# A change to a kernel

A Trainium2 kernel in raw Bass. Each change is traced through the code before it is run; then its result is given, and at the end why.

## The inputs

From the reference program:

~~~python
D_MODEL = 2048
BATCH = 1
SEQ = 256
DEPTH = 1
HEAD_DIM = 128
N_HEADS = 4
BRANCH_WIDTH = N_HEADS * HEAD_DIM
N_BRANCHES = 4
DIFF_DIM = HEAD_DIM // 2
IDX_HEADS = 16
IDX_DIM = 64
TOPK_MAX = 256
DILATED_CONFIGS = ((128, 1), (512, 4), (2048, 16))
N_BUCKETS = 32
MAX_DISTANCE = 2048
BLOCK_Q = 128
RMS_EPS = 1e-6
N_BIAS_HEADS = 3 * N_HEADS
QKV_COLS = 3 * BRANCH_WIDTH
IN_SIZES = (N_BRANCHES * BRANCH_WIDTH, N_BRANCHES * D_MODEL, QKV_COLS, IDX_HEADS * IDX_DIM,
            IDX_DIM, IDX_HEADS, QKV_COLS, N_HEADS, QKV_COLS, QKV_COLS)
IN_OFFSETS = tuple(int(o) for o in np.cumsum(IN_SIZES)[:-1])
N_IN = int(sum(IN_SIZES))
MIX_WIDTH = D_MODEL
GROUP_WIDTH = MIX_WIDTH // 4
N_HEADS_PER_MIXER = GROUP_WIDTH // HEAD_DIM
CHUNK = 128
SHORT_CONV = 3
CONFORMER_CONV = 31
POOL_WINDOWS = (2, 4, 8, 16)
POOL_GROUP = GROUP_WIDTH // len(POOL_WINDOWS)
D_FF = ((8 * D_MODEL // 3 + 255) // 256) * 256
PLE_DIM = 256
EPS = 1e-6
A_COLS = 2 * GROUP_WIDTH
def setup_inputs(seed=0):
    out = dict(first_inputs(seed))
    for name, value in second_inputs(seed + 1).items():
        if name != "x":
            out[name + "_2"] = value
    return out
def setup_inputs(seed=0):
    import zlib
    import numpy as np
    out = dict(_drawn_inputs(seed))
    spreads = {}
    factors = {'diff_lk1': 5.892,
     'diff_lq2': 6.225,
     'diff_subln_w': 3.534,
     'sgu_ln_g_2': 6.134,
     'sgu_ln_b_2': 33.152,
     'sgu_b_2': 4.474,
     'cf_conv_b_2': 5.005,
     'cf_ln_g_2': 3.726,
     'cf_ln_b_2': 8.0,
     'norm_ple_g_2': 34.9,
     'pool_scale_2': 3.158,
     'norm_ffn_g_2': 3.449}
    for name, (base, spread) in spreads.items():
        noise = np.random.default_rng([zlib.crc32(name.encode()), seed]).standard_normal(out[name].shape)
        drawn = base * np.exp(spread * noise) if base else spread * noise
        out[name] = jnp.asarray(drawn.astype(out[name].dtype))
    for name, factor in factors.items():
        out[name] = (out[name] * factor).astype(out[name].dtype)
    return out
~~~

## The kernel

This version passes the check below. Parts that the changes do not touch are left out, as marked.

~~~python
from contextlib import ExitStack
import numpy as np
import concourse.bass as bass
from concourse import mybir
F32 = mybir.dt.float32
F32R = mybir.dt.float32r
I32 = mybir.dt.int32
ACT = mybir.ActivationFunctionType
ALU = mybir.AluOpType
AX = mybir.AxisListType
NEG = -1.0e30
TAKEN = -3.0e38
EPS = 1e-6
R, MORE_R = 5, 6
# ... lines 15 to 20 left out
WIDE, NARROW = slice(0, 256), slice(256, 384)
# ... lines 22 to 28 left out
def flat(ap):
    return ap.rearrange("p a b -> p (a b)")
def c4(ap):
    return ap.rearrange("p (c t) -> p c t", c=4)
class Group:
    def __init__(self, number, name, kind, W, cols, parts, first):
        self.number, self.name, self.kind, self.W, self.cols, self.parts = number, name, kind, W, cols, parts
        self.first, self.last = first, first + len(parts) - 1
# ... lines 37 to 39 left out
        self.freed = self.crossed = 0
# ... lines 41 to 52 left out
def plan(A):
    groups, units = [], []
    def group(name, kind, W, cols, parts):
        g = Group(len(groups), name, kind, W, cols, parts, len(units))
# ... lines 57 to 64 left out
    for i, base in enumerate((10240, 12880, 14420, 15956)):
# ... lines 66 to 73 left out
    def mixed(name, W, cols, banks):
        g = Group(len(groups), name, "S", W, cols, STEPS, len(units))
# ... lines 76 to 109 left out
    def down(js, turn):
# ... lines 111 to 115 left out
        for f in range(4):
            g = Group(len(groups), ("down", 4 * turn + f), "N", A["w_down_2"][0], 512 * f,
# ... lines 118 to 128 left out
    for j in range(1, 10):
        gate_up(j)
        down((j - 1,), j - 1)
    gate_up(10)
    down((9, 10), LAST_TURN)
# ... lines 134 to 139 left out
    freed, crossed = {True: 0, False: 0}, 0
    for g in groups:
        freed[g.by_act] += g.kind != "S"
        g.freed = freed[g.by_act]
# ... lines 144 to 149 left out
def fills(units):
    def first(name):
        return min(u for u, (g, _) in enumerate(units) if g.name == name)
    def behind(name):
        return max(u for u, (g, _) in enumerate(units) if g.name == name) + 1
# ... lines 155 to 161 left out
    landed = [0] * (R + MORE_R)
    places, loads = {}, []
    def take(u, key, until, W=None, k0=0, nk=4, pieces=()):
# ... lines 165 to 169 left out
        after, slot = free.pop(0)
        if W is not None and len(loads) >= 2:
            landed[slot] += 16 * len(pieces)
        places[key] = (slot, after, landed[slot])
# ... lines 174 to 176 left out
    for u, (g, i) in enumerate(units):
        if g.kind == "S":
            if i:
                continue
            for role in FILLED_EARLY if g.name[0] == "gs" else FILLED:
                until = u + STEPS.index("e" if role == "b" else role)
                if role in SOURCE:
                    n, k0 = SOURCE[role]
                    take(u, (g.name, role), until, g.W[n], k0, 4, [(g.cols[n], 512)])
# ... lines 186 to 189 left out
        pieces = [(g.cols, g.width)] if isinstance(g.cols, int) else [(c, 256) for c in g.cols or ()]
# ... lines 191 to 194 left out
def build_hybrid(nc, A, C, out, scratch):
    with ExitStack() as ctx:
# ... lines 197 to 206 left out
        with ExitStack() as here:
            in_X = sb("squares in X", [128, 4, 2, 1024], F32, here)
        XHL = sb("XHL", [128, 16, 2, 256], F32R)
        XH, XL = XHL[:, :, 0, :], XHL[:, :, 1, :]
# ... lines 211 to 274 left out
        with ExitStack() as p2:
            sb("below X", [128, 8192], F32, p2)
            X = sb("X", [128, 2, 2048], F32, p2)
# ... lines 278 to 293 left out
        with ExitStack() as p4:
            S1B = sb("S1B", [128, 512], F32, p4)
            SU3 = sb("SU3", [128, 512], F32, p4)
            CG = sb("CG", [128, 1024], F32, p4)
            THF = sb("THF", [128, 1024], F32, p4)
            HB = sb("HB", [128, 2, 512], F32, p4)
# ... lines 300 to 305 left out
        CG1, CG2 = CG[:, 0:512], CG[:, 512:1024]
# ... lines 307 to 352 left out
        bank_act, bank_dve, crossed = sem("bank_act"), sem("bank_dve"), sem("crossed")
# ... lines 354 to 370 left out
        flip_turned, flip_high, flip_low = sem("flip_turned"), sem("flip_high"), sem("flip_low")
# ... lines 372 to 386 left out
        ffn_scales, p_landed, p_turned, ph_made, pt_made = [sem(n) for n in (
            "ffn_scales", "p_landed", "p_turned", "ph_made", "pt_made")]
# ... lines 389 to 403 left out
            role = STEPS[i]
            return places[g.name, "b" if role == "e" else role]
        def block_of(j):
            return j % 2
        def turned(n):
            return n + 1 - sum(m < n for m in MOVES)
        def area_read(n):
            return max(m for m in range(n) if m not in MOVES) + 1
        def squared(n):
            return 2 * MOVES.index(n) + 2
        def landed_square(n):
            i = MOVES.index(n)
            return squares_moved[i % 2], 256 * (i // 2 + 1)
        def by_squares(x):
            return x.rearrange("p (r k t c) -> p r k t c", r=4, k=4, t=2)
        def turning(b):
# ... lines 420 to 425 stand in the diff
            return x.rearrange("p k (t q c) -> p (k t) q c", t=2, q=4)
        def order(g):
            return g.name[1] + (GATES if g.name[0] == "S" else 0)
        def copied(g, n):
            return sum_copied, 4 * order(g) + {"P1": 1, "P5": 2, "U2": 3, "U3": 4}[n]
        def opened(m, n):
            return gate_made, 2 * m + {"t1": 1, "t0": 2}[n]
        def second_gate(m):
            return up_made, m + 1
        def gates(m, n):
            return gates_ready, 3 * m + {"N2": 1, "N1 t1": 2, "N1 t0": 3}[n]
        def gate(j, n):
            return gate_made, 2 * GATES + 3 * j + {"t1": 1, "t0": 2, "gated": 3}[n]
        def up(j, n):
            return up_made, GATES + 3 * j + {"t0": 1, "t1": 2, "hidden": 3}[n]
        def added(b, f):
            return branch_added, 4 * b - 4 + f + 1
        def freed(name):
            return named[name].freed
        def done(name):
            return named[name].last + 1
        def bank(g):
            return psA[:, g.pair, :] if g.pair < 2 else psB[:, 0, :]
        def quarter(g, name):
            n = g.banks[name]
            c = slice(512 * (n % 2), 512 * (n % 2) + 512)
            return psB[:, 0, c] if n >= 4 else psA[:, n // 2, c]
        def sums(g):
            ps = bank(g).rearrange("p (c a t) -> p c a t", c=2, a=2)
            return ps[:, :, 0, :], ps[:, :, 1, :]
        def halves(g):
            name, n = g.name
# ... lines 458 to 464 stand in the diff
        ATTEND = {s + i: (b, i) for b, s, n in ((0, 32, 6), (1, 43, 6), (2, 59, 11), (3, 75, 6)) for i in range(n)}
        OUT, MIXERS, OUT2 = [named[n].first for n in (("out", 0), ("cf", 0), ("out2", 0))]
        EARLY = (MIXERS + 26, MIXERS + 29, MIXERS + 30)
        ATTENDED = {38: 0, 49: 1, 72: 2, 81: 3}
        MOVEDA = {42: 0, 53: 1, 76: 2}
        LAST_GATES = named["gs", GATES - 1].first
        MERGE = {OUT: 2, OUT + 1: 3}
        MOVEDM = {LAST_GATES + 8: 0, LAST_GATES + 9: 1}
        TURN1 = {OUT + 6 + 4 * f: f for f in (2, 3)}
# ... lines 474 to 480 stand in the diff
        ENDED = {g.last + 1: g for g in groups if g.kind == "S"}
        GATE_SUMS = named["gate", 2].first
        SUMS = OUT2 + 10
        FORMS_LOW = {GATE_SUMS + 1: 1, SUMS + 1: 2}
        P_TURN = named["down", LAST_DOWN].first + 3
        PLE = named["ple", 0].first
        TAPS = [(j, c) for j in range(31) for c in range(2)]
        CONV = {MIXERS + 7 + 9 * h + i: (h, TAPS[2 + CHUNK * i if i else 0:2 + CHUNK * i + CHUNK]) for h in range(2) for i in range(9)}
        LAST = ((0, 0, 512), (1, 0, 256), (1, 256, 256))
        LASTP = (bank(groups[-1])[:, 0:512], bank(groups[-1])[:, 512:768], psB[:, 1, 0:256])
        KINDS = ("dsa", "fox", "diff", "dil")
        JOB0, HEAD0 = (0, 4, 8, 16), (0, 4, 8, 12)
        def jobs(b):
            return [(h, c) for h in range(4) for c in range(2)] if b == 2 else [(h, 0) for h in range(4)]
        def turn_of(b, i):
            if b == 2:
# ... lines 497 to 506 left out
        def cols(f):
            return X[:, :, 512 * f:512 * f + 512]
        def scale_cols(gcol, f):
            return [VC[:, gcol + 4 * f + k:gcol + 4 * f + k + 1] for k in range(4)]
        outv = out[0].rearrange("(t p) n -> p t n", p=128)
        xv = A["x"][0].rearrange("(t p) n -> p t n", p=128)
        def sync_program(e):
            def input_half(c):
                for t in range(2):
                    s = slice(1024 * c, 1024 * c + 1024)
# ... lines 517 to 533 left out
            for t in range(2):
                for f in (3, 2):
                    fs = slice(512 * f, 512 * f + 512)
# ... lines 537 to 539 left out
        def gpsimd_program(e):
# ... lines 541 to 555 left out
            def move(n, squares, dst):
                to = dst.rearrange("p (q n) -> p q n", q=4)
                e.wait_ge(squares_turned, squared(n))
                for q in range(4):
                    for r in range(4):
                        e.dma_start(to[32 * r:32 * r + 32, q, :],
                                    squares[32 * q:32 * q + 32, r, :, :, :]).then_inc(landed_square(n)[0], 16)
            def move_x(first, f):
                move(first + f, by_squares(spare(f)[:, 0, :]), spare(f)[:, 1, :])
# ... lines 565 to 586 left out
            for b in range(3):
                move(b, turning(b), flat(YN[:, :, :]))
            for f in range(2):
                move(MERGED + f, turning(f), M[f])
            e.wait_ge(flip_turned, turned(MERGED + 3))
            e.wait_ge(flip_low, MERGED + 2)
            for f in range(4):
                e.dma_start(cols(f), xv[:, :, 512 * f:512 * f + 512]).then_inc(xr_landed[f], 16)
                if f == 0:
                    e.dma_start(FW[:, :], rows(A["final_norm_w"], 2048)).then_inc(fw_landed, 16)
            for f in range(2):
                move_x(FIRST, f)
            e.wait_ge(unit_done, done(("out", 3)))
            e.wait_ge(srd_made, 1)
            e.dma_start(LG[:, 0, :], rows(A["sgu_ln_g_2"], 512)).then_inc(mixers_landed, 16)
            e.dma_start(LG[:, 1, :], rows(A["sgu_ln_b_2"], 512)).then_inc(mixers_landed, 16)
            e.dma_start(BS[:, :], rows(A["sgu_b_2"], 512)).then_inc(mixers_landed, 16)
            e.dma_start(PW[:, :, :], A["pool_w_2"][0].rearrange("g c d -> c g d")).then_inc(mixers_landed, 16)
            for r in range(4):
                e.dma_start(B[32 * r:32 * r + 32, 1, 0:512].rearrange("p (m c) -> p m c", m=16),
                            A["sgu_w_2"][0][:, :, 32 * r:32 * r + 32].rearrange("h (q i) s -> i (h q) s", i=32)
                            ).then_inc(mixers_landed, 16)
            move_x(SECOND, 0)
            e.wait_ge(unit_done, done(("out2", 3)))
            for r in range(4):
                for k in range(2):
                    c = 128 * k + 32 * r
                    e.dma_start(PP[32 * r:32 * r + 32, k, :].rearrange("p (m c) -> p m c", m=8),
                                A["p_2"][0, 0][:, c:c + 32].rearrange("(m i) c -> i m c", i=32)).then_inc(p_landed, 16)
# ... lines 616 to 621 stand in the diff
            def three(dst, A2, B2, first, last):
                e.matmul(dst, A2[0], B2[0], start=first, stop=False, skip_group_check=True)
                e.matmul(dst, A2[0], B2[1], start=False, stop=False, skip_group_check=True)
                return e.matmul(dst, A2[1], B2[0], start=False, stop=last, skip_group_check=True)
            def operand(name, kb):
                if name in ("branch", "out", "out2", "down"):
                    return YH[kb // 4][:, kb % 4, :], YL[kb // 4][:, kb % 4, :]
                if name == "proj":
                    return PH[:, kb, :], PL[:, kb, :]
                return XH[:, kb, :], XL[:, kb, :]
            def await_operand(g, i):
                name, n = g.name
                if name == "narrow" or g.kind == "T2":
                    e.wait_ge(xl_made, 2 * i + 2)
                elif name in ("qi", "z", "v", "q", "k", "gate"):
                    e.wait_ge(xl_made, i + 1)
                elif name == "branch":
                    e.wait_ge(flip_low, n // 4 + 1)
                elif name == "out":
                    e.wait_ge(flip_low, MERGED + i + 1)
                elif name in ("cf", "v2", "u2", "zd", "scc", "sch", "bg"):
                    e.wait_ge(flip_low, FIRST + i + 1)
                elif name == "out2":
                    e.wait_ge(mix_low, i + 1)
                elif name == "down":
                    e.wait_ge(flip_low, HIDDEN + n // 4 + i + 1)
                elif name == "proj":
                    e.wait_ge(pt_made, 1)
                else:
                    e.wait_ge(flip_low, THIRD + i + 1)
# ... lines 652 to 660 left out
            def bank_free(g):
# ... lines 662 to 677 left out
                if name == "down" and n == 0:
                    e.wait_ge(*up(0, "t0"))
                    e.wait_ge(*gate(1, "t1"))
                elif name == "down" and n == 1:
                    e.wait_ge(*up(1, "t0"))
                elif name == "down" and n == 2:
                    e.wait_ge(bank_dve, freed(("down", 0)))
                elif name == "down" and n == 3:
                    e.wait_ge(*gate(1, "t0"))
                    e.wait_ge(*up(1, "t1"))
                elif name == "down" and n < LAST_DOWN:
                    turn, f = divmod(n, 4)
                    if f == 0:
                        e.wait_ge(bank_dve, freed(("down", n - 1)))
# ... lines 692 to 697 left out
                    else:
                        e.wait_ge(bank_dve, freed(("down", n - 3)))
                elif name == "down" and n == LAST_DOWN:
                    e.wait_ge(bank_dve, freed(("down", n - 1)))
                elif name == "down" and n == LAST_DOWN + 1:
# ... lines 703 to 707 left out
            def gates_free(m, name):
# ... lines 709 to 716 left out
                elif name == "D" and m == 0:
                    e.wait_ge(flip_low, 4)
                elif name == "D":
                    e.wait_ge(bank_dve, freed(("branch", 2 * m + 2)))
            def mixed_free(j, name):
                if name == "A":
                    if j == 0:
                        e.wait_ge(flip_low, SECOND + 1)
# ... lines 725 to 727 left out
                    else:
                        e.wait_ge(bank_dve, freed(("down", 4 * (j - 2) + 1)))
                elif name == "D" and j == 1:
                    e.wait_ge(*gate(0, "t0"))
                elif name == "D" and j:
                    e.wait_ge(bank_dve, freed(("down", 4 * (j - 2) + 2)))
# ... lines 734 to 738 left out
            def mixed(u):
# ... lines 740 to 745 left out
                t0, t1 = slice(0, 128), slice(128, 256)
                def product(name, AH, AL, first, last):
                    dst = quarter(g, name)
                    for k in range(4):
                        c = slice(512 * k, 512 * k + 512)
                        x = three(dst, (AH[:, k, :], AL[:, k, :]), (hh[:, c], ll[:, c]), first and k == 0, last and k == 3)
                    return x
                def block(name, kb, t, first=False, last=False):
                    return product(name, XH[:, kb:kb + 4, t], XL[:, kb:kb + 4, t], first, last)
# ... lines 755 to 765 left out
                elif role == "p2":
                    if j == 0 and not early:
                        e.wait_ge(flip_low, SECOND + 3)
# ... lines 769 to 775 left out
                elif role == "p3":
                    if j == 0 and not early:
                        e.wait_ge(flip_low, SECOND + 4)
# ... lines 779 to 798 left out
            def unit(u):
# ... lines 800 to 812 left out
                if g.kind == "T2":
                    places = [(c, kb, slice(256 * j + 128 * c, 256 * j + 128 * c + 128), ps[:, 512 * c:512 * c + 512])
                              for j, (_, kb) in enumerate(part) for c in range(2)]
                    for n, (c, kb, s, both) in enumerate(places):
                        e.matmul(both, hh[:, s], XHL[:, kb, :, :].rearrange("p a t -> p (a t)"), start=i == 0 and n < 2,
                                 stop=False, skip_group_check=True)
                    e.wait_ge(lo_made, u + 1)
                    for n, (c, kb, s, both) in enumerate(places):
                        x = e.matmul(both[:, 256:512], ll[:, s], XH[:, kb, :], start=False,
# ... lines 822 to 824 left out
                for j, (_, kb) in enumerate(part):
                    first = i == 0 and j == 0
                    last = i == len(g.parts) - 1 and j == len(part) - 1
                    AH, AL = operand(g.name[0], kb)
                    if u < 2:
                        piece_made(u, j)
                    if g.kind == "narrow":
                        c = slice(84 * j, 84 * j + 84)
                        x = three(ps[0:84, 0:256], (hh[:, c], ll[:, c]), (AH, AL), first, last)
                    elif g.kind == "N":
                        c = slice(512 * j, 512 * j + 512)
                        for t in range(2):
                            s = slice(128 * t, 128 * t + 128)
                            x = three(ps[:, 512 * t:512 * t + 512], (AH[:, s], AL[:, s]), (hh[:, c], ll[:, c]), first, last)
                    else:
                        for c in range(4):
                            s = slice(512 * j + 128 * c, 512 * j + 128 * c + 128)
# ... lines 842 to 844 left out
            def last_group():
# ... lines 846 to 848 left out
                def part(i, m):
                    t, c0, n = LAST[m]
                    u, s = g.first + i, slice(128 * t, 128 * t + 128)
                    hh, ll = hi[u % H], lo[place(u)[0]]
                    e.wait_ge(lo_made, u + 1)
                    e.wait_ge(flip_low, THIRD + i + 1)
                    for j, (_, kb) in enumerate(g.parts[i]):
                        c = slice(512 * j + c0, 512 * j + c0 + n)
                        x = three(LASTP[m], (XH[:, kb, s], XL[:, kb, s]), (hh[:, c], ll[:, c]),
                                  i == 0 and j == 0, i == 3 and j == 3)
                    return x
                e.wait_ge(flip_low, THIRD + 4)
# ... lines 861 to 866 left out
            def flip(src, pair):
# ... lines 868 to 871 left out
                x.then_inc(flip_turned, 1)
# ... lines 873 to 899 left out
            def index_heads(n):
# ... lines 901 to 907 left out
                for b in range(2):
                    for i in range(2):
                        s = slice(64 * i, 64 * i + 64)
                        e.matmul(L4[2 * b + i][:, 0:256], QI[s, 2 * n + b, 128:256], KI[s, :], start=True, stop=True)
                    for i in range(2):
                        s = slice(64 * i, 64 * i + 64)
# ... lines 914 to 931 left out
            def attend(b, i):
                h = value_of(b, i)
                if h is not None:
                    n, hs = HEAD0[b] + h, slice(128 * h, 128 * h + 128)
# ... lines 936 to 961 left out
                if b == 2 and i < 8 and i % 2 == 0:
# ... lines 963 to 968 left out
                    for c in range(2):
                        s = slice(64 * c, 64 * c + 64)
                        e.matmul(L[c][:, 0:256], QT[s, h, 128:256], KT[s, h, :], start=True, stop=True)
                    for c in range(2):
                        s = slice(64 * c, 64 * c + 64)
# ... lines 974 to 994 left out
            def merge(f):
                src = M[f].rearrange("p (t n) -> p t n", t=2)
                e.wait_ge(*added(3, f))
                e.wait_ge(flip_low, area_read(MERGED + f))
                flip(lambda t, k: src[:, t, 128 * k:128 * k + 128], 1)
            def turn_h(n, f):
                e.wait_ge(flip_low, area_read(n))
                flip(lambda t, k: X[:, t, 512 * f + 128 * k:512 * f + 128 * k + 128], 1)
            def spatial():
# ... lines 1004 to 1006 left out
                e.wait_ge(flip_low, FIRST + 4)
# ... lines 1008 to 1016 left out
            def side(u):
# ... lines 1018 to 1042 left out
                if u in TURN1:
                    e.wait_ge(h_made, TURN1[u] + 1)
                    turn_h(FIRST + TURN1[u], TURN1[u])
# ... lines 1046 to 1053 left out
                if u == MIXERS + 28:
                    ps, w4 = c4(psB[:, 1, :]), c4(B[:, 3, :])
                    e.wait_ge(pool_ready, 1)
                    e.wait_ge(mixers_landed, 8 * 16)
                    e.wait_ge(sgu_made, 1)
                    for g in range(4):
                        x = e.matmul(ps[:, g, :], PW[:, g, :], w4[:, g, :], start=True, stop=True)
                    x.then_inc(pool_dotted, 1)
                if u == MIXERS + 28:
                    e.wait_ge(cv_squared, 1)
                    channel_sum(psB[:, 0, 512:768], CB, channels_summed)
                if u in TURN2:
                    e.wait_ge(bank_dve, freed(("out2", TURN2[u])))
                    turn_h(SECOND + TURN2[u], TURN2[u])
                if u in TURNH:
                    j = TURNH[u]
# ... lines 1070 to 1079 stand in the diff
            e.wait_ge(id_landed, 16)
            turn_x(0, 0)
            e.wait_ge(vn_landed, 16)
            e.transpose(psB[:, 1, 1008:1024], VN[:, :], ID[0:16, 0:16]).then_inc(nw_turned, 1)
            turn_x(0, 1)
            turn_x(1, 0)
            turn_x(1, 1)
            for u in range(n_units - 4):
                side(u)
                unit(u)
                if u == MIXERS + 23:
                    spatial()
            last_group()
        def scalar_program(e):
            steps = [0]
            def finish(x):
# ... lines 1096 to 1098 left out
            def split(u):
                g, i = units[u]
                m = UNIT if g.kind == "S" else g.width * len(g.parts[i])
                slot, _, landed = place(u)
                if g.kind == "S" and STEPS[i] in FORMS:
                    e.wait_ge(form_made, 4 * order(g) + FORMS[STEPS[i]])
                else:
                    e.wait_ge(raw_landed[slot], landed)
# ... lines 1107 to 1109 left out
            def first_split(u, ks):
                for k in ks:
                    s = slice(512 * k, 512 * k + 512)
                    e.wait_ge(first_landed[u][k], 16)
                    e.activation(hi[u][:, s], raw[u][:, s], ACT.Copy).then_inc(first_high if k < 3 else hi_made, 1)
            def high(n, dst, pair, scale):
                ps = c4(psB[:, pair, :])
                e.wait_ge(flip_turned, turned(n))
                if n in (FIRST + 2, FIRST + 3, SECOND + 3):
                    e.wait_ge(flip_low, {FIRST + 2: FIRST + 2, FIRST + 3: FIRST + 1, SECOND + 3: SECOND + 1}[n])
                if isinstance(scale, float):
                    e.activation(dst, ps, ACT.Copy, scale=scale).then_inc(flip_high, 1)
                else:
                    for k in range(4):
                        x = e.activation(dst[:, k, :], ps[:, k, :], ACT.Copy, scale=scale[k])
                    x.then_inc(flip_high, 1)
            def high_moved(n, dst, src, scale):
                e.wait_ge(*landed_square(n))
                if isinstance(scale, list):
                    for k in range(4):
                        x = e.activation(dst[:, k, :].rearrange("p (t q c) -> p t q c", t=2, q=4),
                                         src.rearrange("p (q k t c) -> p k t q c", q=4, k=4, t=2)[:, k, :, :, :],
                                         ACT.Copy, scale=scale[k])
                    x.then_inc(flip_high, 1)
                    return
                e.activation(ordered(dst), moved(src), ACT.Copy, scale=scale).then_inc(flip_high, 1)
            def squares(f, src, dst, made):
                fs = slice(512 * f, 512 * f + 512)
                if f:
                    e.wait_ge(made, f)
                finish(e.activation(JK, src[:, 0, fs], ACT.Square, accum_out=dst[:, f:f + 1]))
                e.activation(JK, src[:, 1, fs], ACT.Square, accum_out=dst[:, 4 + f:5 + f]).then_inc(made, 1)
            def input_squares(half):
                for t in range(2):
                    n = 2 * half + t
                    e.wait_ge(x_landed[2 * t + half], 16)
                    if n:
                        e.wait_ge(squares_made, n)
                    e.activation(flat(YN[:, :, :]), X0[:, t, 1024 * half:1024 * half + 1024], ACT.Square,
                                 accum_out=ssp[:, 2 * t + half:2 * t + half + 1]).then_inc(squares_made, 1)
            def turn_x(f, ks=range(4)):
                for k in ks:
# ... lines 1152 to 1154 left out
                    e.activation(XH[:, c, :], quads[f][:, k, :], ACT.Copy, scale=NW[:, c:c + 1]).then_inc(xh_made, 1)
            def attend(b, i, u):
                h = value_of(b, i)
                if h is not None and b == 2:
                    hs = slice(128 * h, 128 * h + 128)
                    e.wait_ge(values_dotted, HEAD0[b] + h + 1)
                    if h == 0:
                        e.wait_ge(flip_low, 2)
# ... lines 1163 to 1206 left out
            def side(u):
# ... lines 1208 to 1251 left out
                if u in MOVEDA:
# ... lines 1253 to 1255 left out
                    high_moved(b, YH[b], flat(YN[:, :, :]), SUB if b == 2 else 0.5)
                if u in ATTENDED and ATTENDED[u] == 3:
                    high(3, YH[3], 0, 0.5)
                if u in MOVEDM:
                    f = MOVEDM[u]
                    high_moved(MERGED + f, YH[f], M[f], 0.5)
                if u in MERGE:
                    f = MERGE[u]
                    high(MERGED + f, YH[f], 1, 0.5)
                if u in MOVEDX:
                    first, f, g = MOVEDX[u]
                    high_moved(first + f, XH[:, 4 * f:4 * f + 4, :], spare(f)[:, 1, :], scale_cols(g, f))
                if u in TURN1:
                    f = TURN1[u]
                    high(FIRST + f, XH[:, 4 * f:4 * f + 4, :], 1, scale_cols(16, f))
# ... lines 1271 to 1273 left out
                if u in (MIXERS + 6, MIXERS + 15):
                    h = (u - MIXERS - 6) // 9
                    cs = slice(2 * h, 2 * h + 2)
# ... lines 1277 to 1316 left out
                    for c in range(4):
                        x = e.activation(CA[:, c, :], CA[:, c, :], ACT.Identity, scale=VC[:, 68 + c:69 + c], bias=VC[:, 72 + c:73 + c])
                    finish(x)
                    e.activation(CB[:, :, :], CA[:, :, :], ACT.Tanh, scale=0.5).then_inc(conv_tanh, 1)
                if u == MIXERS + 30:
                    e.wait_ge(cn_made, 1)
                    part_high(CA[:, :, :], 2, 0.5)
                if u in TURN2:
                    f = TURN2[u]
                    high(SECOND + f, XH[:, 4 * f:4 * f + 4, :], 1, scale_cols(32, f))
                if u == P_TURN:
                    e.wait_ge(p_turned, 1)
                    e.activation(PH, PT2, ACT.Copy).then_inc(ph_made, 1)
                if u in MOVEDH:
                    j = MOVEDH[u]
                    high_moved(HIDDEN + j, YH[block_of(j)], flat(HB[:, :, :]), 1.0)
# ... lines 1333 to 1341 stand in the diff
                early = g.name[0] == "gs"
                first, third, gates_sum = (GS1B, GSU3, GCG) if early else (S1B, SU3, CG)
                if role == "a":
                    e.wait_ge(unit_done, u + 1)
                    if early and j:
                        e.wait_ge(*gates(j - 1, "N1 t0"))
                    elif early:
                        e.wait_ge(sf_low, 1)
                    elif j:
                        e.wait_ge(*up(j - 1, "hidden"))
                    else:
                        e.wait_ge(sf_low, 2)
                    e.activation(first[:, :], quarter(g, "A"), ACT.Copy).then_inc(sum_copied, 1)
                elif role == "x":
                    e.wait_ge(unit_done, u + 1)
                    if j and early:
# ... lines 1358 to 1396 left out
            def post(g):
# ... lines 1398 to 1411 left out
                elif name == "qi":
                    take(flat(QI[:, 4 * n:4 * n + 4, :]))
# ... lines 1414 to 1427 left out
                elif name == "gate":
                    e.wait_ge(unit_done, g.last + 1)
                    e.wait_ge(flip_low, 3 if n == 0 else 4)
# ... lines 1431 to 1434 left out
                elif name == "out":
# ... lines 1436 to 1438 left out
                    squares(n, X, ss1, ss1_made)
                    e.wait_ge(h_made, n + 1)
                    squares(n, X, ss2, ss2_made)
# ... lines 1442 to 1452 left out
                elif name == "out2":
                    e.wait_ge(bank_dve, g.freed)
                    squares(n, X, ss3, ss3_made)
                elif name == "down" and n >= LAST_DOWN:
                    e.wait_ge(bank_dve, g.freed)
                    squares(n - LAST_DOWN, X, ss4, ss4_made)
# ... lines 1459 to 1461 left out
                elif name == "ple" and n < 3:
                    fs = slice(512 * n, 512 * n + 512)
# ... lines 1464 to 1507 left out
            for m, (t, c, n) in enumerate(LAST):
                ts = slice(512 * t + c, 512 * t + c + n)
# ... lines 1510 to 1518 left out
                for f in range(2):
                    fs = slice(512 * f, 512 * f + 512)
                    e.activation(PJ[:, t, fs], PJ[:, t, fs], ACT.Copy, scale=r5[:, t:t + 1]).then_inc(scaled_act, 1)
                for f in range(2):
                    fs = slice(512 * f, 512 * f + 512)
                    e.wait_ge(scaled_act, 2 * t + f + 1)
                    e.dma_start(outv[:, t, fs], PJ[:, t, fs]).then_inc(out_stored, 16)
        def vector_program(e):
# ... lines 1527 to 1562 left out
            def mixed(u):
# ... lines 1564 to 1566 left out
                def arrived(r):
                    slot, _, landed = places[g.name, r]
                    e.wait_ge(raw_landed[slot], landed)
# ... lines 1570 to 1589 left out
            def gate_up(u):
# ... lines 1591 to 1603 left out
                elif role == "g" and not early:
                    e.wait_ge(fg_tanh, j + 1)
                    e.scalar_tensor_tensor(out=CG[:, :], in0=THF[:, :], scalar=1.0, in1=CG[:, :], op0=ALU.add,
                                           op1=ALU.mult).then_inc(gate_made, 1)
            def ended(g):
# ... lines 1609 to 1616 left out
                e.scalar_tensor_tensor(out=HB[:, 1, :], in0=quarter(g, "A"), scalar=r2h[:, 1:2], in1=CG2, op0=ALU.mult,
                                       op1=ALU.mult).then_inc(up_made, 1)
                e.wait_ge(*up(j, "t0"))
                e.scalar_tensor_tensor(out=HB[:, 0, :], in0=S1B[:, :], scalar=r2h[:, 0:1], in1=CG1, op0=ALU.mult,
                                       op1=ALU.mult).then_inc(up_made, 1)
                if j < 10:
                    e.wait_ge(*up(j, "t1"))
                    turn_squares(HB, turning(block_of(j)), 1)
                    e.wait_ge(*up(j, "hidden"))
                    turn_squares(HB, turning(block_of(j)), 0)
            def input_forms(T, F):
                A11, A12, A21, A22 = [T[:, k:k + 4, t:t + 128] for t in (0, 128) for k in (0, 4)]
                S1, S2, S3, S4 = [F[:, n, :, :] for n in range(4)]
                finish(e.tensor_tensor(T[:, :, :], XH[:, 0:8, :].bitcast(F32), XL[:, 0:8, :].bitcast(F32), ALU.add))
# ... lines 1631 to 1638 left out
            def low(n, dst, dstH, pair, scale):
                ps, dH = c4(psB[:, pair, :]), dstH.bitcast(F32)
                e.wait_ge(flip_high, n + 1)
                if isinstance(scale, float):
                    e.scalar_tensor_tensor(out=dst, in0=ps, scalar=scale, in1=dH, op0=ALU.mult,
                                           op1=ALU.subtract).then_inc(flip_low, 1)
                else:
                    for k in range(4):
                        x = e.scalar_tensor_tensor(out=dst[:, k, :], in0=ps[:, k, :], scalar=scale[k], in1=dH[:, k, :],
                                                   op0=ALU.mult, op1=ALU.subtract)
                    x.then_inc(flip_low, 1)
            def turn_squares(src, to, t):
                e.transpose(to[:, :, :, t, :].rearrange("p r k c -> p k r c"),
                            src[:, t, :].rearrange("p (k r c) -> p k r c", k=4, r=4)).then_inc(squares_turned, 1)
            def turn_x_squares(f):
                for t in range(2):
                    turn_squares(cols(f), by_squares(spare(f)[:, 0, :]), t)
            def low_moved(n, dst, dstH, src, scale):
                e.wait_ge(flip_high, n + 1)
                if isinstance(scale, list):
                    to, h = [x.rearrange("p k (t q c) -> p k t q c", t=2, q=4) for x in (dst, dstH.bitcast(F32))]
                    m = src.rearrange("p (q k t c) -> p k t q c", q=4, k=4, t=2)
                    for k in range(4):
                        for t in range(2):
                            x = e.scalar_tensor_tensor(out=to[:, k, t, :, :], in0=m[:, k, t, :, :], scalar=scale[k],
                                                       in1=h[:, k, t, :, :], op0=ALU.mult, op1=ALU.subtract)
                    x.then_inc(flip_low, 1)
                    return
                to, m, h = ordered(dst), moved(src), ordered(dstH).bitcast(F32)
                if scale is None:
                    e.tensor_tensor(to, m, h, ALU.subtract).then_inc(flip_low, 1)
                    return
                for q in range(4):
                    x = e.scalar_tensor_tensor(out=to[:, :, q, :], in0=m[:, :, q, :], scalar=scale, in1=h[:, :, q, :],
                                               op0=ALU.mult, op1=ALU.subtract)
                x.then_inc(flip_low, 1)
# ... lines 1675 to 1689 left out
            def first_split(u, ks):
                for k in ks:
                    s = slice(512 * k, 512 * k + 512)
# ... lines 1693 to 1698 left out
            def turn_x(f, ks=range(4)):
                for k in ks:
                    c = 4 * f + k
                    e.wait_ge(xh_made, 4 * f + 2 * (k // 2) + 2)
                    x = e.scalar_tensor_tensor(out=XL[:, c, :], in0=quads[f][:, k, :], scalar=NW[:, c:c + 1],
                                               in1=XH[:, c, :].bitcast(F32), op0=ALU.mult, op1=ALU.subtract)
# ... lines 1705 to 1749 left out
            def attend(b, i):
                h = value_of(b, i)
                if h is not None and b != 2:
                    hs, z = slice(128 * h, 128 * h + 128), Z2[:, b % 2]
                    e.wait_ge(values_dotted, HEAD0[b] + h + 1)
                    if h == 0:
                        e.wait_ge(bank_dve, freed(("z", b)))
                        if b:
                            e.wait_ge(flip_low, b)
# ... lines 1759 to 1805 left out
            def diff_norm():
# ... lines 1807 to 1814 left out
                for t in range(2):
                    for h in range(4):
                        hs = slice(128 * h, 128 * h + 128)
# ... lines 1818 to 1835 left out
            def conv_start(h):
                cs = slice(2 * h, 2 * h + 2)
# ... lines 1838 to 1868 left out
            def pool_means():
# ... lines 1870 to 1874 left out
                for g, (S, n) in enumerate(((P1, 2), (P2, 4), (P1, 8), (P2, 16))):
# ... lines 1876 to 1879 left out
            def side(u):
# ... lines 1881 to 1923 left out
                if u in ATTENDED and ATTENDED[u] < 3:
# ... lines 1925 to 1929 left out
                    for t in range(2):
                        turn_squares(YN, turning(b), t)
                if u in MOVEDA:
# ... lines 1933 to 1935 left out
                    low_moved(b, YL[b], YH[b], flat(YN[:, :, :]), SUB if b == 2 else 0.5)
                if u in ATTENDED and ATTENDED[u] == 3:
                    low(3, YL[3], YH[3], 0, 0.5)
                if u == LAST_GATES + 2:
                    e.wait_ge(unit_done, LAST_GATES)
                    for f in range(2):
                        e.wait_ge(*added(3, f))
                        for t in range(2):
                            turn_squares(M[f].rearrange("p (t n) -> p t n", t=2), turning(f), t)
                if u in MOVEDM:
                    f = MOVEDM[u]
                    low_moved(MERGED + f, YL[f], YH[f], M[f], 0.5)
                if u in MERGE:
                    f = MERGE[u]
                    low(MERGED + f, YL[f], YH[f], 1, 0.5)
# ... lines 1951 to 1954 left out
                if u in MOVEDX:
                    first, f, g = MOVEDX[u]
                    kb = slice(4 * f, 4 * f + 4)
                    low_moved(first + f, XL[:, kb, :], XH[:, kb, :], spare(f)[:, 1, :], scale_cols(g, f))
                if u in TURN1:
                    f = TURN1[u]
                    low(FIRST + f, XL[:, 4 * f:4 * f + 4, :], XH[:, 4 * f:4 * f + 4, :], 1, scale_cols(16, f))
# ... lines 1962 to 2034 left out
                if u in TURN2:
                    f = TURN2[u]
                    low(SECOND + f, XL[:, 4 * f:4 * f + 4, :], XH[:, 4 * f:4 * f + 4, :], 1, scale_cols(32, f))
                if u == BEGIN[0] + 3:
                    e.wait_ge(ss3_made, 4)
                    row_sums(ss3, v2)
                    mean_eps(v2, 2048)
                    yi = rr_.bitcast(I32)
                    finish(e.tensor_scalar(yi, v2.bitcast(I32), 1, None, ALU.logical_shift_right))
                    e.tensor_scalar(yi, yi, -1.0, float(0x5F3759DF), ALU.mult, ALU.add).then_inc(root_begun, 1)
                if u == P_TURN - 1:
                    e.wait_ge(p_landed, 8 * 16)
                    e.wait_ge(unit_done, done(("S", 10)))
                    e.transpose(flat(PT2), flat(PP[:, :, :])).then_inc(p_turned, 1)
                if u == P_TURN:
                    e.wait_ge(ph_made, 1)
                    e.tensor_tensor(PL, PT2, PH.bitcast(F32), ALU.subtract).then_inc(pt_made, 1)
                if u in MOVEDH:
                    j = MOVEDH[u]
                    low_moved(HIDDEN + j, YL[block_of(j)], YH[block_of(j)], flat(HB[:, :, :]), None)
# ... lines 2055 to 2063 stand in the diff
                    mean_eps(v2, 2048)
                    rsqrt(v2, hr3, w2_)
                    e.tensor_scalar(hr3, hr3, 0.5, None, ALU.mult).then_inc(ple_scale, 1)
            def post(g):
                name, n = g.name
                ps = bank(g)
                if name == "z":
                    z = Z2[:, n % 2, :, :].rearrange("p t n -> p (t n)")
                    e.wait_ge(z_tanh, n + 1)
                    e.scalar_tensor_tensor(out=z, in0=z, scalar=1.0, in1=ps, op0=ALU.add, op1=ALU.mult).then_inc(bank_dve, 1)
                elif g.kind == "T2":
                    dst = halves(g)
                    e.wait_ge(crossed, g.crossed)
                    x = e.tensor_tensor(dst, sums(g)[0], dst, ALU.add)
                    if name == "k":
                        finish(x)
# ... lines 2080 to 2082 left out
                elif name == "branch":
                    b, f = n // 4, n % 4
                    e.wait_ge(unit_done, g.last + 1)
                    if b == 0:
                        e.wait_ge(bank_act, freed(("gate", f)))
                        if f == 0:
                            e.wait_ge(flip_low, 3)
                        else:
                            e.wait_ge(flip_turned, turned(3))
# ... lines 2092 to 2101 left out
                elif name == "out":
                    e.wait_ge(unit_done, g.last + 1)
                    e.wait_ge(xr_landed[n], 16)
                    e.tensor_tensor(cols(n), cols(n), ps.rearrange("p (t n) -> p t n", t=2), ALU.add).then_inc(bank_dve, 1)
                    e.wait_ge(ss1_made, n + 1)
                    e.wait_ge(fw_landed, 16)
                    e.tensor_tensor(cols(n), cols(n), over(FW[:, 512 * n:512 * n + 512], 2), ALU.mult).then_inc(h_made, 1)
# ... lines 2109 to 2111 left out
                elif name == "cf":
                    cs = slice(2 * n, 2 * n + 2)
# ... lines 2114 to 2139 left out
                    e.wait_ge(unit_done, g.last + 1)
                    e.tensor_tensor(t, c4(ps), c4(B[:, 2, :]), ALU.mult).then_inc(bank_dve, 1)
                    part_low(t, 1, 1.0, 4)
                elif name == "out2":
                    e.wait_ge(unit_done, g.last + 1)
                    for t in range(2):
                        c = slice(512 * n, 512 * n + 512)
                        x = e.scalar_tensor_tensor(out=X[:, t, c], in0=X[:, t, c], scalar=r1[:, t:t + 1],
                                                   in1=ps[:, 512 * t:512 * t + 512], op0=ALU.mult, op1=ALU.add)
                    x.then_inc(bank_dve, 1)
                    if n == 0:
                        e.wait_ge(bank_dve, g.freed)
                        turn_x_squares(n)
                elif name == "down":
                    f = n % 4
# ... lines 2155 to 2160 stand in the diff
                        th = THF[:, 512 * t:512 * t + 512]
                        if t:
                            e.wait_ge(bank_act, g.freed)
                        else:
                            e.wait_ge(ple_tanh, n + 1)
                        finish(e.scalar_tensor_tensor(out=th, in0=th, scalar=1.0, in1=PJ[:, t, fs], op0=ALU.add, op1=ALU.mult))
                        e.scalar_tensor_tensor(out=X[:, t, fs], in0=th, scalar=0.5, in1=X[:, t, fs], op0=ALU.mult,
                                               op1=ALU.add).then_inc(ple_sum, 1)
                    e.wait_ge(ple_sum, 2 * n + 2)
                    e.wait_ge(fg_landed, 16)
                    finish(e.tensor_tensor(PJ[:, :, fs], cols(n), over(FG[:, fs], 2), ALU.mult))
            e.memset(RB[:, :], 1.0).then_inc(rb_filled, 1)
            e.memset(QI[:, 0:4, :], 0.0).then_inc(zeros_made, 1)
            turn_x(0, (0, 1))
            first_split(0, (0,))
# ... lines 2176 to 2179 left out
            for u in range(n_units):
# ... lines 2181 to 2189 left out
                if u == GATE_SUMS:
                    e.wait_ge(flip_turned, turned(3))
                    input_forms(GXT, GSS)
                if u == SUMS:
                    e.wait_ge(flip_low, SECOND + 2)
# ... lines 2195 to 2201 left out
            fs = slice(1536, 2048)
            for m, (t, c, n) in enumerate(LAST):
                th, v = THF[:, 512 * t + c:512 * t + c + n], v2[:, t:t + 1]
                xs = slice(1536 + c, 1536 + c + n)
# ... lines 2206 to 2233 left out
def _constants():
# ... lines 2235 to 2254 left out
    for g, w in enumerate((2, 4, 8, 16)):
# ... lines 2256 to 2282 left out
~~~

## The check

Each version is built for the chip and then run in the instruction-level simulator with its race detector on. The run must end, and the outputs must be finite and agree with the reference within bounds. A version can fail by a data race, a semaphore race, a deadlock, NaN or inf, wrong values, a read of memory that it has not written, or a refusal by the build. The simulator fills memory that was never written with NaN and refuses most reads of bytes that still belong to an earlier tile.

## Change 1, to the kernel above

~~~diff
--- before.py
+++ after.py
@@ -420,6 +420,10 @@
             return by_squares(blocks[b][0][:, 1024:2048])
         def spare(f):
             return in_X[:, 3 - f, :, :]
+        def last_spare(f):
+            if f in (1, 2):
+                return in_X[:, f + 1, 0, :], in_X[:, f + 1, 1, :]
+            return CG[:, :], flat(HB[:, :, :])
         def moved(x):
             return x.rearrange("p (q m c) -> p m q c", q=4, m=8)
         def ordered(x):
@@ -458,7 +462,7 @@
             dst, n = (QI, n + 1) if name == "qi" else ({"q": QT, "k": KT}[name], n % 2)
             return dst[:, 2 * n:2 * n + 2, :]
         MERGED, FIRST, SECOND, HIDDEN, THIRD = 4, 8, 12, 16, 27
-        MOVES = (0, 1, 2, MERGED, MERGED + 1, FIRST, FIRST + 1, SECOND) + tuple(HIDDEN + j for j in range(10))
+        MOVES = (0, 1, 2, MERGED, MERGED + 1, FIRST, FIRST + 1, SECOND) + tuple(HIDDEN + j for j in range(10)) + tuple(THIRD + f for f in range(4))
         HEADS = {13 + 2 * n: range(4 * n, 4 * n + 4) for n in range(4)}
         TOPK = {21 + n: (2 * n, 2 * n + 1) for n in range(4)}
         FORGET = {27 + h: h for h in range(4)}
@@ -474,7 +478,7 @@
         TURN2 = {OUT2 + 6 + 4 * f: f for f in (1, 2, 3)}
         BEGIN = [named["S", j].first for j in range(11)]
         LAST_DOWN = 4 * LAST_TURN
-        TURN3 = {named["down", LAST_DOWN + f].last + 2: f for f in range(4)}
+        MOVED3 = {named["down", LAST_DOWN].last + n: f for f, n in enumerate((4, 5, 9, 11))}
         MOVEDX = {OUT + 8: (FIRST, 0, 16), OUT + 12: (FIRST, 1, 16), OUT2 + 8: (SECOND, 0, 32)}
         TURNH = {named["down", LAST_DOWN].first + 1: 10}
         MOVEDH = {BEGIN[j + 1] + 8: j for j in range(10)}
@@ -616,6 +620,12 @@
             ffn_root()
             for j in range(10):
                 move(HIDDEN + j, turning(block_of(j)), flat(HB[:, :, :]))
+            for f in range(4):
+                squares, landed = last_spare(f)
+                if f >= 2:
+                    e.wait_ge(flip_low, THIRD + f - 1)
+                move(THIRD + f, by_squares(squares), landed)
+            e.wait_ge(flip_low, THIRD + 4)
             e.wait_ge(unit_done, done(("down", LAST_DOWN + 3)))
             e.dma_start(FG[:, :], rows(A["final_norm_g_2"], 2048)).then_inc(fg_landed, 16)
         def tensor_program(e):
@@ -1070,10 +1080,6 @@
                     e.wait_ge(*up(j, "hidden"))
                     e.wait_ge(flip_low, HIDDEN + j)
                     flip(lambda t, k: HB[:, t, 128 * k:128 * k + 128], 1)
-                if u in TURN3:
-                    e.wait_ge(bank_dve, freed(("down", LAST_DOWN + TURN3[u])))
-                    e.wait_ge(pt_made, 1)
-                    turn_h(THIRD + TURN3[u], TURN3[u])
             e.wait_ge(zeros_made, 1)
             for _ in range(WARM):
                 e.matmul(psA[:, 0, 0:256], QI[:, 0, 0:128], QI[:, 0, :], start=True, stop=True)
@@ -1333,9 +1339,9 @@
                 if u in TURNH:
                     j = TURNH[u]
                     high(HIDDEN + j, YH[block_of(j)], 1, 1.0)
-                if u in TURN3:
-                    f = TURN3[u]
-                    high(THIRD + f, XH[:, 4 * f:4 * f + 4, :], 1, scale_cols(48, f))
+                if u in MOVED3:
+                    f = MOVED3[u]
+                    high_moved(THIRD + f, XH[:, 4 * f:4 * f + 4, :], last_spare(f)[1], scale_cols(48, f))
             def mixed(u):
                 g, i = units[u]
                 role, j = STEPS[i], g.name[1]
@@ -2055,9 +2061,10 @@
                 if u in TURNH:
                     j = TURNH[u]
                     low(HIDDEN + j, YL[block_of(j)], YH[block_of(j)], 1, 1.0)
-                if u in TURN3:
-                    f = TURN3[u]
-                    low(THIRD + f, XL[:, 4 * f:4 * f + 4, :], XH[:, 4 * f:4 * f + 4, :], 1, scale_cols(48, f))
+                if u in MOVED3:
+                    f = MOVED3[u]
+                    kb = slice(4 * f, 4 * f + 4)
+                    low_moved(THIRD + f, XL[:, kb, :], XH[:, kb, :], last_spare(f)[1], scale_cols(48, f))
                 if u == PLE:
                     e.wait_ge(ss4_made, 4)
                     row_sums(ss4, v2)
@@ -2155,6 +2162,12 @@
                     e.wait_ge(unit_done, g.last + 1)
                     e.wait_ge(bank_dve, g.freed - 1)
                     e.tensor_tensor(cols(f), cols(f), ps.rearrange("p (t n) -> p t n", t=2), ALU.add).then_inc(bank_dve, 1)
+                    if n >= LAST_DOWN:
+                        e.wait_ge(bank_dve, g.freed)
+                        if f == 0:
+                            e.wait_ge(flip_turned, turned(HIDDEN + 10))
+                        for t in range(2):
+                            turn_squares(cols(f), by_squares(last_spare(f)[0]), t)
                 elif name == "ple" and n < 3:
                     fs = slice(512 * n, 512 * n + 512)
                     for t in range(2):
~~~

### Trace

1. The hunks, in order.
- `last_spare(f)`: `in_X[:, 2]` for f=1, `in_X[:, 3]` for f=2, `CG` with `HB` for f=0 and 3.
- `MOVES` gains 27 to 30.
- `TURN3` (L+2, 3, 5, 7, with L the last unit of the first final down group) becomes `MOVED3` (L+4, 5, 9, 11).
- Pool issues four more moves, with `flip_low` waits for f>=2 and one before `FG`.
- PE loses the THIRD flips with their `bank_dve` and `pt_made` waits.
- ACT swaps `high` for `high_moved`.
- DVE swaps `low` for `low_moved`, and makes the squares in the down post.

2. Counts. `MOVES` now has 22 entries, and 27..30 are indices 18..21. `squared` gives 38, 40, 42, 44. Each earlier move has two `turn_squares`, 36 in all, and the new post adds two per f, reaching 44. `turned(HIDDEN + 10)` is 27-18=9, matching flips 3, 6, 7, 10, 11, 13, 14, 15 and 26. No earlier `turned` value changes, since it subtracts only smaller members. These counts agree.

3. Landing semaphores. One move has 16 DMAs of 16, so 256. Index 18 waits `squares_moved[0]` at 2560, 19 waits `[1]` at 2560, and 20 and 21 wait 2816. Can move 20 fill the count of move 18? The Trainium skill's DMA page warns that two DMAs in flight on one semaphore can satisfy a wait early. Pool waits `flip_low` >= 28 before move 20. Value 28 means low(27) is done, which waited for high(27), which waited for landing 2560. Move 21 waits 29, covering index 19. Moves 18 and 19 follow DVE transposes placed after the lows of HIDDEN+8 and HIDDEN+9. The shared counters are therefore separated.

4. CG and HB, f=0. Could HB be overwritten under the PE flip of HIDDEN+10? Pool's move 18 needs `squares_turned` 38, and DVE makes those only after `e.wait_ge(flip_turned, turned(HIDDEN + 10))`, which is 9. CG's last reader is DVE's hidden-product work. Closed. For f=3, CG is rewritten in the post of down +3, whose last unit is L+5. Low(27) at L+4 is earlier on DVE and implies that the first move landed, and Pool has `flip_low` 29 before writing HB. Closed.

5. Squares source. `tensor_tensor(cols(f), ...)` increments `bank_dve`, and `e.wait_ge(bank_dve, g.freed)` precedes the transpose. That closes the same-engine read after write, which the Trainium skill's Vector page says DRAIN does not protect. Operands are SBUF fp32 in the same form as `turn_x_squares`, and each scratch is written in full by 16 DMAs before it is read.

6. Where is `in_X`? It is taken inside `with ExitStack() as here`, which ends before `XHL` is taken. Its 4*2*1024*4 = 32768 bytes equal `XHL`'s 16*2*256*4 = 32768. So `in_X[:, j]` lies over XHL blocks 4j..4j+3. The printed waits in `high` agree: FIRST+2 writes blocks 8..11 and waits for low of FIRST+1, whose `spare(1)` is `in_X[:, 2]`. FIRST+3 writes 12..15 and waits for low of FIRST, whose spare is `in_X[:, 3]`.

7. Overwriting old XH. f=1 puts squares on blocks 8, 9 and landed data on 10, 11. f=2 uses 12, 13 and 14, 15. The S readers on PE precede the down units, and the post waits `unit_done` for its group. The down groups read YH and proj reads PH. Closed. The destination of f=0 (blocks 0..3) and of f=1 (4..7) overlaps no scratch.

8. f=2 destination. High(29) on ACT at L+9 writes blocks 8..11, over `last_spare(1)`, which DVE's low(28) reads at L+5. `high_moved` waits only for `landed_square`. Move 20 needed `flip_low` 28, which covers low(27), not low(28). Another chain: ACT's post of down +3 waits `bank_dve` at that group's count, and DVE raises it in its own post at L+5, behind low(28) in its in-order queue. That post probably precedes L+9 on ACT, so this pair looks closed, subject to the omitted loop placement.

9. f=3 destination. High(30) on ACT at L+11 writes blocks 12..15. Blocks 14, 15 hi are inside `in_X[:, 3, 1, :]`, which low(29) on DVE reads as `src` at L+9. What orders them?
- `landed_square(30)` is move 21. It needed `squares_turned` 44, made in the post of down +3 at L+5, before low(29).
- It also needed `flip_low` 29, which is low(28) done. Low(29) gives 30.
- The flip waits in `high` name FIRST+2, FIRST+3 and SECOND+3 only, and `high_moved` has none.
- The down posts are already behind both engines, so they give nothing.
- A chain through the proj posts and `unit_done` to `lo_made` may exist, but the scalar and vector loop bodies and the proj post are left out.
So ACT could overwrite the landed square while DVE subtracts from it. In the passing code the analogous pair, low of FIRST+1 at OUT+12 and high of FIRST+2 at OUT+14, has the same two-unit gap and carries an explicit `flip_low` wait.

10. Removed PE waits. Proj still waits for `pt_made`. `last_group` waits `flip_low` THIRD+4 before `psB[:, 1, 0:256]`. The `bank_dve` waits for the final down groups also left PE. Whether proj or ple bank waits relied on them is in omitted `bank_free` lines, so that stays open.

11. f=0 squares follow L and are used at L+4. f=1 squares follow L+1 and are used at L+5. f=2 follows L+3, used at L+9. f=3 follows L+5, used at L+11. Pool's wait of 29 is met by low(28), which needs only move 19. The `FG` wait of 31 needs all four lows, and no low needs `fg_landed`. No cycle appears.

12. Weighing. Counts, landing semaphores and the CG/HB reuse hold. The exposed access is high(30) over blocks 14, 15 against low(29)'s read of `in_X[:, 3, 1, :]`, with high(29) against low(28) a weaker case. No printed wait orders the first pair, and only unseen loop waits could. The forecast is a data race, with real room for a pass through those hidden waits.

Verdict before the run: it fails with a data race (chance of passing: 46 in 100).

### Result

The version failed with a data race.

~~~text
RaceCondition: Single-core race (core 0)
WRITE(XHL) without proper synchronization with prior op READ(squares in X) which is Activation instruction #833, but this WRITE is only synchronized with Activation instructions through #830.
Prior Instruction I-2968 : ACT Activation wait:S[squares_moved0]>=2816 out=[dt.float32r@XHL_set+4096:[[8192, 128], [1, 256]]] in=[dt.float32@squares in X_set+7168:[[8192, 128], [32, 2], [256, 4], [1, 32]], 0, dt.float32@VC_set+56:[[93, 128], [1, 1]], 0] func=ActivationFunctionType.Copy 
Current Instruction I-2983 : ACT Activation out=[dt.float32r@XHL_set+7168:[[8192, 128], [1, 256]]] in=[dt.float32@HB_set+128:[[1024, 128], [32, 2], [256, 4], [1, 32]], 0, dt.float32@VC_set+62:[[93, 128], [1, 1]], 0] func=ActivationFunctionType.Copy 
~~~

## Trying a fix

Step 9 has the right write but names only DVE's reader. The message's prior operation, I-2968, is ACT's `high_moved` of THIRD+2: it writes `XHL` at 4096 (block 8) and reads `in_X` at 7168, the landed half `in_X[:, 3, 1, :]`. The current I-2983 is ACT's `high_moved` of THIRD+3, k=2, from `HB` at 128 into `XHL` at 7168, block 14: the same bytes. ACT's synchronization reaches #830, short of #833. The `MOVED3` lines brought scratch under these destinations without a wait. The repair must order the write behind both readers. `flip_low` at 30 does: `low_moved` of 29 follows `flip_high` 30. Blocks 10 and 11 for f=2 get the same treatment with 29.

~~~diff
--- before.py
+++ after.py
@@ -1342,4 +1342,6 @@
                 if u in MOVED3:
                     f = MOVED3[u]
+                    if f >= 2:
+                        e.wait_ge(flip_low, THIRD + f)
                     high_moved(THIRD + f, XH[:, 4 * f:4 * f + 4, :], last_spare(f)[1], scale_cols(48, f))
             def mixed(u):
~~~

ACT now writes blocks 8 to 11 only after low 28, and blocks 12 to 15 only after low 29, so both readers of each landed square are finished; DVE's lows inherit that order through `flip_high`. The awaited lows sit at L+5 and L+9, ahead of L+9 and L+11, so a cycle is unlikely. No count or space changes. The remaining risk is a second race in a left-out proj or ple line that relied on the removed PE waits. Chance of passing: 82 in 100.

The patched version passed the check.

The run confirms that the `flip_low` waits cure the race; the patched version was not run on a chip. The wait for 29 was not tested alone, and likely repeats order that the `bank_dve` wait of step 8 already gave, though the loop placement that this rests on is left out. What is given up is the freedom to start the f=3 output before the previous `low_moved` has finished. The same wait could stand inside `high_moved`, beside `landed_square`, as `high` does for FIRST+2.

## Why change 1 failed

A landing count orders a copy behind its own input, not behind the readers of another staged copy whose bytes its output takes, unless Pool had waited for those readers before it issued the move. The rule comes from the message and the overlap of `in_X` with `XHL`. On a chip the ACT pair is likely harmless, since the Trainium skill's PSUM page calls ACT's queue strict FIFO, but DVE's read can meet overwritten data (not run). Before the change these flips went through PSUM, with no scratch under `XHL`.

The trace in hindsight. The forecast of a data race was right. Step 9 decided it: it had the bytes, the f=3 write and the missing wait, though the trace did not list ACT's own high(29) among the readers. Steps 2, 3 and 6 hold as well.

Steps 8 and 10 rested on left-out lines, and step 9 left a hidden chain open. The message closes that doubt for step 9: had ACT observed low(29), it would also have been ordered behind high(29).

The weaker pair of step 8, high(29) over low(28)'s source, was not reported before the failure, so it was likely ordered already. The patched version makes that order explicit.

To carry over. When a staged copy is placed in memory that a later output also takes, check that the output's write is ordered behind every reader of that copy, on every engine, by its own wait or by an earlier one, and not only behind the landing of its own input.
